# A change to a kernel

A Trainium2 kernel in Tile for eight cores. Each change is traced through the code before it is run; then its result is given, and at the end why.

## The inputs

From the reference program:

~~~python
D_MODEL = 1024
BATCH = 1
SEQ = 512
DEPTH = 1
CHUNK = 64
GMLP_GROUPS = 8
GMLP_GROUP_DIM = 64
GMLP_WIDTH = GMLP_GROUPS * GMLP_GROUP_DIM
GMLP_BLOCK = 128
DIFF_HEADS = 8
DIFF_QK_DIM = 64
DIFF_V_DIM = 2 * DIFF_QK_DIM
DIFF_QK_WIDTH = DIFF_HEADS * 2 * DIFF_QK_DIM
DIFF_WIDTH = DIFF_HEADS * DIFF_V_DIM
Q_BLOCK = 128
N_GROUPS = 4
EXPERTS_PER_GROUP = 8
N_EXPERTS = N_GROUPS * EXPERTS_PER_GROUP
EXPERT_TOPK = 2
EXPERT_HIDDEN = 512
DISPATCH_BLOCK = 256
ALPHA = (2.0 * DEPTH) ** 0.25
BETA = (8.0 * DEPTH) ** -0.25
LN_EPS = 1e-5
RMS_EPS = 1e-5
OFF_U = 0
OFF_V = OFF_U + GMLP_WIDTH
OFF_Q = OFF_V + GMLP_WIDTH
OFF_K = OFF_Q + DIFF_QK_WIDTH
OFF_VAL = OFF_K + DIFF_QK_WIDTH
OFF_GA = OFF_VAL + DIFF_WIDTH
OFF_GB = OFF_GA + D_MODEL
IN_WIDTH = OFF_GB + D_MODEL
kernel_name = 'hybrid_gmlp_diffattn_hmoe_deepnorm'
~~~

The reference program's inputs, by name, type and shape, before any split over the cores:

~~~text
x: bfloat16 [1, 512, 1024]
w_in: bfloat16 [1, 1024, 6144]
b_in: bfloat16 [1, 6144]
sg_ln_g: bfloat16 [1, 512]
sg_ln_b: bfloat16 [1, 512]
sg_w: bfloat16 [1, 8, 128, 128]
sg_b: bfloat16 [1, 8, 128]
w_branch_a: bfloat16 [1, 512, 1024]
lam_q1: bfloat16 [1, 64]
lam_k1: bfloat16 [1, 64]
lam_q2: bfloat16 [1, 64]
lam_k2: bfloat16 [1, 64]
subln_g: bfloat16 [1, 128]
w_branch_b: bfloat16 [1, 1024, 1024]
w_out: bfloat16 [1, 1024, 1024]
ln1_g: bfloat16 [1, 1024]
ln1_b: bfloat16 [1, 1024]
w_group: bfloat16 [1, 1024, 4]
b_group: bfloat16 [1, 4]
w_expert: bfloat16 [1, 1024, 32]
b_expert: bfloat16 [1, 32]
w_gate: bfloat16 [1, 32, 1024, 512]
w_up: bfloat16 [1, 32, 1024, 512]
w_down: bfloat16 [1, 32, 512, 1024]
ln2_g: bfloat16 [1, 1024]
ln2_b: bfloat16 [1, 1024]
~~~

## The kernel

This version passes the check below. Parts that the changes do not touch are left out, as marked.

~~~python
import math
from contextlib import ExitStack, nullcontext
import numpy as np
import concourse.bass as bass
import concourse.tile as tile
from concourse import mybir
from concourse.libnrt import (
    TRN2_NUM_CORES_PER_NODE,
    PhysicalAddress,
    get_dma_mask_from_physical,
    logical_to_physical_core_id,
)
BF = mybir.dt.bfloat16
F32 = mybir.dt.float32
AF = mybir.ActivationFunctionType
OP = mybir.AluOpType
AX = mybir.AxisListType
GROUPS = [list(range(8))]
ALPHA = 2.0 ** 0.25
ALL8 = ("core_a", "core_b", "hbm")
CAP = 64
ROWS = 32
PARTS = [(n, hf) for n in range(2) for hf in range(2)]
ARMS = 4 * TRN2_NUM_CORES_PER_NODE
def input_shard_spec():
    return {
        "sg_ln_g": (None, ALL8),
        "sg_ln_b": (None, ALL8),
# ... lines 29 to 36 left out
    }
def _split(v):
    import ml_dtypes
    hi = float(np.float32(v).astype(ml_dtypes.bfloat16))
    return hi, float(np.float32(v - hi).astype(ml_dtypes.bfloat16))
def _consts():
    p = np.arange(128)
    slopes = np.zeros((8, 128), np.float32)
    alibi = np.zeros((8, 2, 512), np.float32)
    kk = np.arange(512)
    for h in range(8):
        slope = 2.0 ** -(h + 1)
        slopes[h] = slope
        alibi[h, 0] = slope * 64 * (kk // 64)
        alibi[h, 1] = slope * (kk % 64)
    return slopes, alibi
def kernel(tc, ins, outs):
    nc = tc.nc
# ... lines 55 to 60 left out
    dep = mybir.DependencyInfo(mybir.DependencyClass.Sync, mybir.DependencyReason.DATA)
    with tc.sbuf_pool(name="sb", bufs=1) as sb, tc.sbuf_pool(name="wk", bufs=2) as wk, tc.psum_pool(
        name="ps", bufs=1
    ) as ps:
        def gbank(name):
            return ps.tile([128, 512], F32, name=name, tag="g", bufs=6)
        def tbank(name):
            return ps.tile([128, 1024], BF, name=name, tag="tp", bufs=2)
        ident = sb.tile([128, 128], BF, name="ident")
        xt = sb.tile([128, 4, 1024], BF, name="xt", tag="sA")
        x2 = x[0].rearrange("(i p) d -> p i d", p=128)
        for i in range(4):
            nc.sync.dma_start(out=xt[:, i, :], in_=x2[:, i, :])
        ones = sb.tile([128, 128], BF, name="ones")
# ... lines 75 to 80 left out
        actw = sb.tile([128, 2], F32, name="actw")
# ... lines 82 to 86 left out
        wgt = sb.tile([128, 8, 256], BF, name="wgt", tag="sD")
        wqk = sb.tile([128, 8, 2, 128], BF, name="wqk", tag="sE")
        wvv = sb.tile([128, 8, 192], BF, name="wvv", tag="sF")
        wu = sb.tile([128, 8, 64], BF, name="wu", tag="sG")
# ... lines 91 to 98 left out
        brow = sb.tile([1, 768], BF, name="brow")
# ... lines 100 to 107 left out
        rows = sb.tile([1, 704], BF, name="rows")
        roff = {}
        late = []
        off = 0
        for n, ap in (
            ("lam_q1", ins["lam_q1"][:, :]), ("lam_k1", ins["lam_k1"][:, :]),
# ... lines 114 to 117 left out
        ):
            w = ap.shape[1]
            if n in ("sg_b", "b_group", "b_expert"):
                late.append((rows[:, off : off + w], ap))
            else:
                nc.gpsimd.dma_start(out=rows[:, off : off + w], in_=ap)
            roff[n] = (off, off + w)
            off += w
        def row(a, b=None):
            return rows[:, roff[a][0] : roff[b or a][1]]
        qT = [sb.tile([66, 512], BF, name=f"qT{c}") for c in range(2)]
        kT = [sb.tile([66, 512], BF, name=f"kT{c}") for c in range(2)]
# ... lines 130 to 132 left out
        upper = sb.tile([128, 128], BF, name="upper")[:]
# ... lines 134 to 136 left out
        iota1 = sb.tile([128, 64], BF, name="iota1")[:]
# ... lines 138 to 140 left out
        same = sb.tile([128, 8, 16], BF, name="same")
# ... lines 142 to 150 left out
        above = sb.tile([128, 128], BF, name="above")
        nc.gpsimd.tensor_tensor(out=above[:], in0=samef, in1=upper, op=OP.mult)
        twos = sb.tile([64, 128], BF, name="twos")
        nc.gpsimd.memset(twos[:], float(CAP // ROWS))
        sel2 = sb.tile([2, 2, 64], BF, name="sel2")
# ... lines 156 to 160 left out
        fold = sb.tile([128, 112], BF, name="fold")
        nc.gpsimd.tensor_tensor(out=fold[:, 0:64], in0=ident[:, 0:64], in1=ident[:, 64:128], op=OP.add)
        nc.gpsimd.tensor_tensor(out=fold[:, 64:96], in0=fold[:, 0:32], in1=fold[:, 32:64], op=OP.add)
        nc.gpsimd.tensor_tensor(out=fold[:, 96:112], in0=fold[:, 64:80], in1=fold[:, 80:96], op=OP.add)
        selq = sb.tile([128, 4, 64], BF, name="selq")
        nc.gpsimd.memset(selq[:], 0.0)
        for q in range(4):
            nc.gpsimd.tensor_copy(out=selq[:, q, q * 16 : q * 16 + 16], in_=fold[:, 96:112])
        for out, in_ in late:
            nc.gpsimd.dma_start(out=out, in_=in_)
        sgw = sb.tile([128, 128], BF, name="sgw")
        nc.sync.dma_start(out=sgw[:], in_=ins["sg_w"][0, 0])
        slope = sb.tile([128, 1], F32, name="slope")
        nc.sync.dma_start(out=slope[:], in_=slope_d[bass.ds(pid, 1), :].rearrange("a p -> p a"))
        wa = sb.tile([128, 4, 128], BF, name="wa")
        wb = sb.tile([128, 2, 8, 512], BF, name="wb", tag="sH")
        wo = sb.tile([128, 2, 8, 512], BF, name="wo", tag="sI")
        sta = sb.tile([128, 8, 8], F32, name="sta")
        tgr = sb.tile([128, 8, 2, 64], BF, name="tgr")
        sgr = sb.tile([128, 4, 512], BF, name="sgr")
        yar = sb.tile([128, 8, 64], BF, name="yar")
        otr = sb.tile([128, 8, 64], BF, name="otr")
        stack = ExitStack()
        cc = stack.enter_context(
            tc.collective(replica_groups=GROUPS, shared_outs=[sta[:], tgr[:], sgr[:], otr[:], yar[:], wb[:], wo[:]], sems=7)
        )
        lnr = sb.tile([2, 4, 512], BF, name="lnr", tag="sL")
        wr = sb.tile([128, 8, 36], BF, name="wr")
        halfm = sb.tile([128, 128], F32, name="halfmt")
        DEPTH = 6
        queue = []
        def load(out, in_, size=1, depth=DEPTH):
            with tc.issue_after(queue[-1].ins) if queue else nullcontext():
                d = nc.sync.dma_start(out=out, in_=in_)
            if len(queue) >= depth:
                tc.add_manual_dep(d.ins, queue[-depth].ins.name, dep, reason="order")
            queue.extend([d] * size)
        LN = ("ln1_g", "ln1_b", "ln2_g", "ln2_b")
        load(out=wa[:], in_=ins["w_branch_a"][0].rearrange("(p k) c -> p k c", k=4))
        wgr = sb.tile([128, 2, 4, 4], BF, name="wgr")
        wer = sb.tile([128, 2, 4, 32], BF, name="wer")
# ... lines 202 to 206 left out
        def load_half(t, n, q, gate=None):
            half = ins[n][0].rearrange("(k p) c -> p k c", p=128)
            load(
                out=t[:, q, bass.ds(pid % 2 * 4, 4), :], in_=half[:, :, q * 512 : q * 512 + 512], size=4, depth=32
            )
            if gate is not None:
                tc.add_manual_dep(queue[-1].ins, gate.ins.name, dep, reason="order")
        load_half(wb, "w_branch_b", 0)
        wg_t = [sb.tile([128, 8, 512], BF, name=f"wg{e}") for e in range(4)]
        wu_t = [sb.tile([128, 8, 512], BF, name=f"wu{e}") for e in range(2)]
        wd_t = [sb.tile([128, 4, 1024], BF, name=f"wd{e}") for e in range(2)]
        def load_k(t, n, e, ks=range(8), depth=DEPTH):
            for k in ks:
                load(out=t[:, k, :], in_=ins[n][0, e, k * 128 : k * 128 + 128, :], depth=depth)
        PIECES = ((0, 512), (512, 256), (768, 256))
        def load_n(t, e, n):
            off, width = PIECES[n]
            c = slice(off, off + width)
            v = ins["w_down"][0, e].rearrange("(k p) c -> p k c", p=128)
            step = 512 // width
            for k in range(0, 4, step):
                load(out=t[:, k : k + step, c], in_=v[:, k : k + step, c])
        mhalf = sb.tile([128, 4], F32, name="mhalf")
        nc.vector.memset(mhalf[:], -0.5)
        epsr = sb.tile([1, 2, 2], F32, name="epsr")
# ... lines 232 to 235 left out
        def warm(n, data, gate=None):
            bank = gbank("warm")
            for j in range(n):
                mm = nc.tensor.matmul(bank[:, 0 : data.shape[1]], ones, data, start=True, stop=True)
                if j == 0 and gate is not None:
                    tc.add_manual_dep(mm.ins, gate.ins.name, dep, reason="order")
        warm(22, ones)
        xT = sb.tile([128, 8, 512], BF, name="xT", tag="sB")
# ... lines 244 to 250 left out
        val = sb.tile([128, 4, 128], BF, name="val")
        vg = sb.tile([128, 4, 64], F32, name="vg")
        def vals(i2):
            g = gbank(f"vv{i2}")
            for i in (2 * i2, 2 * i2 + 1):
                dst = g[:, (i % 2) * 192 : (i % 2) * 192 + 192]
                for k in range(8):
                    nc.tensor.matmul(
                        dst, xT[:, k, i * 128 : i * 128 + 128], wvv[:, k, :], start=k == 0, stop=False
                    )
                nc.tensor.matmul(dst, ones[0:1, :], brow[:, 512:704], start=False, stop=True)
            gv = g[:, 0:384].rearrange("p (i c) -> p i c", i=2)
            nc.scalar.activation(vg[:, 2 * i2 : 2 * i2 + 2, :], gv[:, :, 128:192], AF.Gelu)
            nc.vector.tensor_copy(out=val[:, 2 * i2 : 2 * i2 + 2, :], in_=gv[:, :, 0:128])
# ... lines 265 to 268 left out
        for j, off in enumerate((0, 128, 256, 384, 704)):
            w = min(128, 768 - off)
            nc.tensor.matmul(bcp[0:w, j : j + 1], brow[:, off : off + w], ones[0:1, 0:1], start=True, stop=True)
        bcol = sb.tile([128, 5], F32, name="bcol")
        nc.vector.tensor_copy(out=bcol[:, 0:4], in_=bcp[:, 0:4])
        nc.vector.tensor_copy(out=bcol[0:64, 4:5], in_=bcp[0:64, 4:5])
        bsc = sb.tile([128, 4], F32, name="bsc")
# ... lines 276 to 280 left out
        uT = sb.tile([64, 512], BF, name="uT")
# ... lines 282 to 285 left out
        lng = sb.tile([128, 2, 64], F32, name="lng")
        nc.scalar.copy(out=lng[:].rearrange("p a c -> p (a c)"), in_=mis[:, 128:256])
        st = sb.tile([128, 2, 4], F32, name="st")
        vsq = sb.tile([128, 4, 64], F32, name="vsq", tag="sM")
# ... lines 290 to 293 left out
        idl = sb.tile([128, 2, 128], BF, name="idl")
        xsel = sb.tile([128, 2, 192], BF, name="xsel")
        hsum = sb.tile([128, 64], F32, name="hsum")
        diffm = sb.tile([128, 128], F32, name="diffm")
# ... lines 298 to 313 left out
        dist = sb.tile([128, 128], F32, name="dist")
        diag = sb.tile([128, 128], BF, name="diag")
        ident_s = sb.tile([128, 128], BF, name="idents")
# ... lines 317 to 327 left out
        cc.wait_inc(cc.sems[0], inc, acquire=[sta[:]])
        lp = sb.tile([1, 2, 64], F32, name="lp")
# ... lines 330 to 332 left out
        le = sb.tile([1, 4], F32, name="le")
# ... lines 334 to 336 left out
        lr = sb.tile([1, 1], F32, name="lr")
        onef = sb.tile([1, 128], F32, name="onef")
        nc.vector.memset(onef[:], 1.0)
        sm = sb.tile([128, 8], F32, name="sm")
        nc.vector.tensor_reduce(out=sm[:], in_=sta[:].rearrange("p r f -> p f r"), axis=AX.X, op=OP.add)
        mu = sb.tile([128, 4], F32, name="mu")
        nc.vector.tensor_scalar(out=mu[:], in0=sm[:, 0:4], scalar1=1.0 / 512, scalar2=None, op0=OP.mult)
        mu2 = sb.tile([128, 4], F32, name="mu2")
        nc.vector.tensor_tensor(out=mu2[:], in0=mu[:], in1=mu[:], op=OP.mult)
        vr = sb.tile([128, 4], F32, name="vr")
# ... lines 347 to 349 left out
        rs = sb.tile([128, 4], F32, name="rs")
# ... lines 351 to 358 left out
        vn = sb.tile([128, 4, 64], F32, name="vn", tag="sN")
# ... lines 360 to 384 left out
        swT = sb.tile([128, 128], BF, name="swT")
# ... lines 386 to 392 left out
        nlam = sb.tile([128, 1], F32, name="nlam")
        with tc.issue_after(k_ins.ins):
            nc.vector.tensor_copy(out=nlam[:], in_=mis2[:, 0:1])
        subc = sb.tile([128, 1], F32, name="subc")
        nc.vector.tensor_scalar(out=subc[:], in0=mis[:, 0:1], scalar1=1.0 - lam_init, scalar2=None, op0=OP.mult)
        vn1 = sb.tile([128, 4, 64], F32, name="vn1")
# ... lines 399 to 401 left out
        vn2 = sb.tile([128, 4, 64], BF, name="vn2")
# ... lines 403 to 431 left out
        def scores(i):
            nk = (i + 1) * 128
            nm = sb.tile([128, 2], F32, name=f"nm{i}")
            l = sb.tile([128, 2], F32, name=f"l{i}")
# ... lines 436 to 448 left out
            for c in range(2):
                e = sb.tile([128, nk], BF, name=f"e{i}{c}")
# ... lines 451 to 453 left out
        def weights(i, es, l):
            nk = (i + 1) * 128
            r = sb.tile([128, 2], F32, name=f"r{i}")
            nc.vector.reciprocal(r[:], l[:])
            dg = wk.tile([128, 2, 128], BF, name="dg")
# ... lines 459 to 469 left out
            ats = wk.tile([128, 512], BF, name="ats")
# ... lines 471 to 475 left out
        oT = sb.tile([128, 512], BF, name="oT")
        r_ins = []
        def values(i, ats):
# ... lines 479 to 484 left out
            ms = sb.tile([128, 1], F32, name=f"ms{i}")
            osq = wk.tile([128, 128], F32, name="osq")
            nc.scalar.activation(osq[:], o[:, 0:128], AF.Square, scale=128.0 ** -0.5, accum_out=ms[:])
            rr = sb.tile([128, 1], F32, name=f"rr{i}")
# ... lines 489 to 491 left out
        def finish(i, o, rr, _):
            on = wk.tile([128, 128], BF, name="on")
            nc.vector.tensor_scalar(out=on[:], in0=o[:, 0:128], scalar1=rr[:], scalar2=None, op0=OP.mult)
            otp = tbank(f"otp{i}")
            t_ins = nc.tensor.transpose(otp[:, 0:128], on[:], ident)
            o_ins = nc.vector.tensor_scalar(
                out=oT[:, i * 128 : i * 128 + 128], in0=otp[:, 0:128], scalar1=subc[:], scalar2=None, op0=OP.mult
            )
            return t_ins, o_ins
        tg = sb.tile([128, 2, 512], BF, name="tg", tag="sK")
        def gates():
            for j in range(2):
                g = gbank(f"gt{j}")
                for k in range(8):
                    nc.tensor.matmul(
                        g[:], wgt[:, k, j * 128 : j * 128 + 128], xT[:, k, :], start=k == 0, stop=k == 7
                    )
                    if k == 7:
                        nc.scalar.activation(tg[:, j, :], g[:], AF.Tanh, bias=bsc[:, j : j + 1], scale=0.5)
                    yield
        gate_steps = gates()
        def gate(n):
            for _ in range(n):
                next(gate_steps, None)
# ... lines 516 to 524 left out
        for i in range(4):
            dst = gm[0:64, i * 128 : i * 128 + 128]
            nc.tensor.matmul(dst, vn2[:, i, :], swT[:], start=True, stop=False)
            nc.tensor.matmul(dst, ones[0:1, 0:64], row("sg_b"), start=False, stop=True)
        sgT = sb.tile([64, 512], BF, name="sgT")
        nc.vector.tensor_tensor(out=sgT[:], in0=uT[:], in1=gm[0:64, :], op=OP.mult)
# ... lines 531 to 533 left out
        cc.wait_inc(cc.sems[2], inc, acquire=[sgr[:]])
# ... lines 535 to 537 left out
        gate(2)
        def send_gates(j):
            return cc.remote_dma_broadcast_einops(
                tgr[:, :, j, :], tg[:, j, :], remote_sem=cc.sems[1], rearrange="R p (S f) -> S p R f"
            )
# ... lines 543 to 551 left out
        t_ins, _ = finish(2, *ov2)
        with tc.issue_after(t_ins.ins):
            ya = gbank("ya")
            for c in range(4):
                ya_mm = nc.tensor.matmul(ya[:], wa[:, c, :], sgr[:, c, :], start=c == 0, stop=c == 3)
        yas = sb.tile([128, 512], BF, name="yas")
        nc.scalar.copy(out=yas[:], in_=ya[:])
        with tc.issue_after(ya_mm.ins):
            finish(1, *ov1)
        last_o, o_ins = finish(0, *ov0)
# ... lines 562 to 564 left out
        cc.wait_inc(cc.sems[3], inc, acquire=[otr[:]])
# ... lines 566 to 568 left out
        cc.wait_inc(cc.sems[4], inc, acquire=[yar[:]])
        inc_g += send_gates(1)
        cc.wait_inc(cc.sems[1], inc_g, acquire=[tgr[:]])
        lnp = {}
        for j, n in enumerate(LN):
            g = gbank("lnb" + n)
            with tc.issue_after(last_o.ins):
                nc.tensor.matmul(g[:], sel2, lnr[:, j, :], start=True, stop=True)
            t = sb.tile([128, 512], BF, name=n + "_t")
            nc.scalar.copy(out=t[:], in_=g[:])
            lnp[n] = t
        stack.close()
        with tc.issue_after(r_ins[-1].ins):
            nc.gpsimd.tensor_copy(out=wr[:, :, 0:4], in_=wgr[:].rearrange("p h c e -> p (h c) e"))
            nc.gpsimd.tensor_copy(out=wr[:, :, 4:36], in_=wer[:].rearrange("p h c e -> p (h c) e"))
        mx = gbank("mx")
        for j in range(2):
            for hf in range(2):
                nc.tensor.matmul(
                    mx[:], xsel[:, j, 64 - hf * 64 : 192 - hf * 64],
                    xt[:, bass.ds(tpid // 2, 1), hf * 512 : hf * 512 + 512].rearrange("p a c -> p (a c)"),
                    start=j + hf == 0, stop=False, skip_group_check=True,
                )
        tgv = tgr[:].rearrange("p r j t -> p (r j t)")
        zT = sb.tile([128, 8, 64], BF, name="zT")
        z1 = sb.tile([128, 512], BF, name="z1", tag="sz0")[:]
        z2 = sb.tile([128, 512], BF, name="z2", tag="sz1")[:]
# ... lines 596 to 600 left out
        for hf in range(2):
            yb = gbank(f"yb{hf}")
            for m in range(4 * hf, 4 * hf + 4):
                for k in range(8):
# ... lines 605 to 607 left out
                    )
            sl = slice(hf * 256, hf * 256 + 256)
            with tc.issue_after(zt_ins.ins) if hf else nullcontext():
                nc.vector.scalar_tensor_tensor(
                    out=z2[:, sl], in0=tgv[:, 512 + hf * 256 : 768 + hf * 256], scalar=1.0, in1=yb[:, 0:256],
# ... lines 613 to 615 left out
        for k in range(8):
            for hf in range(2):
                nc.tensor.matmul(
                    mx[hf * 64 : hf * 64 + 64, :], zT[:, k, :], wo[:, hf, k, :],
                    start=False, stop=k == 7, skip_group_check=True,
                )
        def layer_bank(nm, n):
            pm = gbank(nm + "pm")
            nc.tensor.matmul(pm[:, 0:2], onef[:], epsr[:, n, :], start=True, stop=False, skip_group_check=True)
            return pm
        def layer_stats(bs, nm, pm, root=False):
            mv = sb.tile([128, 2], F32, name=nm + "mv")
            nc.vector.bn_aggr(out=mv[:], in_=bs[:])
            if root:
                nc.tensor.matmul(pm[:, 0:2], halfm[:], mv[:], start=False, stop=True, skip_group_check=True)
                pmean = gbank(nm + "pmean")
                nc.tensor.matmul(pmean[:, 0:1], halfm[:], mv[:, 0:1], start=True, stop=True, skip_group_check=True)
                va = sb.tile([128, 1], F32, name=nm + "va")
                rstd = sb.tile([128, 1], F32, name=nm + "rstd")
                nc.scalar.activation(va[:], pm[:, 0:1], AF.Square, bias=mv[:, 0:1], scale=-1.0)
                nc.scalar.activation(rstd[:], pm[:, 1:2], AF.Sqrt, bias=va[:])
                return pmean, rstd
            nc.tensor.matmul(pm[:, 0:2], halfm[:], mv[:], start=False, stop=True, skip_group_check=True)
            nc.tensor.matmul(pm[:, 2:3], diffm[:], mv[:, 0:1], start=True, stop=True, skip_group_check=True)
            mm = pm
            va = sb.tile([128, 1], F32, name=nm + "va")
            nc.vector.tensor_scalar(
                out=va[:], in0=pm[:, 2:3], scalar1=pm[:, 2:3], scalar2=pm[:, 1:2], op0=OP.mult, op1=OP.add
            )
            rstd = sb.tile([128, 1], F32, name=nm + "rstd")
            nc.gpsimd.tensor_tensor(out=rstd[:], in0=va[:], in1=mhalf[:, 0:1], op=OP.pow)
            return mm, rstd
        def layer_apply(s, gam, bet, out, mean, rstd, pieces, inner=False):
            t = sb.tile([128, 512], F32, name="lnt", tag="lnt")
            w = 512 // pieces
            cols = [slice(n * w, n * w + w) for n in range(pieces)]
            def centre(c):
                return nc.vector.scalar_tensor_tensor(
                    out=t[:, c], in0=s[c.start // 256][:, 0:256] if inner else s[:, c], scalar=mean[:, 0:1], in1=gam[:, c], op0=OP.subtract, op1=OP.mult
                )
            def scale(c):
                return nc.vector.scalar_tensor_tensor(
                    out=out[:, c], in0=t[:, c], scalar=rstd[:], in1=bet[:, c], op0=OP.mult, op1=OP.add
                )
            if inner:
                ahead = centre(cols[0])
                with tc.issue_after(ahead.ins):
                    nc.vector.reciprocal(rstd[:], rstd[:])
                done = scale(cols[0])
                with tc.issue_after(done.ins):
                    centre(cols[1])
                    scale(cols[1])
            else:
                for c in cols:
                    centre(c)
                for c in cols:
                    scale(c)
        hall = sb.tile([128, 4, 1024], BF, name="hall", tag="sA")
        Er = sb.tile([128, 4, 4], F32, name="Er")
        Fr = sb.tile([128, 4, 1], F32, name="Fr")
        rec = sb.tile([128, ROWS // 16, 1024], BF, name="rec")
        mostr = sb.tile([128, 8, 1], F32, name="mostr")
        cc = stack.enter_context(
            tc.collective(replica_groups=GROUPS, shared_outs=[hall[:], Er[:], Fr[:], rec[:], mostr[:]], sems=7)
        )
        hb = sb.tile([128, 512], BF, name="hb")
        pm1 = layer_bank("l1", 0)
        bs1 = sb.tile([128, 6], F32, name="bs1")
        nc.vector.bn_stats(out=bs1[:], in_=mx[:])
        mean, rstd = layer_stats(bs1, "l1", pm1)
        layer_apply(mx, lnp["ln1_g"], lnp["ln1_b"], hb, mean, rstd, 1)
        inc = 0
        for hf in range(2):
            inc += cc.remote_dma_broadcast_einops(
                hall[:, :, hf * 512 : hf * 512 + 512], hb[hf * 64 : hf * 64 + 64, :], remote_sem=cc.sems[0],
                repeat="R (q t) f -> S (R t) q f", sizes={"q": 4},
            )
        cc.wait_inc(cc.sems[0], inc, acquire=[hall[:]])
        htp = tbank("htp")
        for c in range(4):
            nc.tensor.transpose(
                htp[:, c * 128 : c * 128 + 128], hb[:].rearrange("p (j c) -> p c j", c=4)[:, c, :], ident
            )
        hT = sb.tile([128, 4, 128], BF, name="hT")
        nc.vector.tensor_copy(out=hT[:].rearrange("p c t -> p (c t)"), in_=htp[:, 0:512])
        lgp = gbank("lgp")
        for hf in range(2):
            for c in range(4):
                nc.tensor.matmul(
                    lgp[0:64, 0:36], hT[:, c, hf * 64 : hf * 64 + 64], wr[:, hf * 4 + c, :],
                    start=hf == 0 and c == 0, stop=False,
                )
        nc.tensor.matmul(lgp[0:64, 0:36], ones[0:1, 0:64], row("b_group", "b_expert"), start=False, stop=True)
        warm(6, hb[:])
        lg = lgp[0:64, 0:36]
        ngx = sb.tile([64, 1], F32, name="ngx")
        nc.vector.tensor_reduce(out=ngx[:], in_=lg[:, 0:4], axis=AX.X, op=OP.max, negate=True)
        ge = sb.tile([64, 4], F32, name="ge")
        gs = sb.tile([64, 1], F32, name="gs")
        pen = sb.tile([64, 4], F32, name="pen")
        pen_ins = nc.vector.tensor_scalar(out=pen[:], in0=lg[:, 0:4], scalar1=ngx[:], scalar2=0.0, op0=OP.add, op1=OP.is_lt)
        em = sb.tile([64, 32], F32, name="em")
# ... lines 718 to 722 left out
        tc.add_manual_dep(ge_ins.ins, em_ins.ins.name, dep, reason="order")
        nt = sb.tile([64, 1], F32, name="nt")
        nt_ins = nc.vector.tensor_reduce(out=nt[:], in_=em[:], axis=AX.X, op=OP.max, negate=True)
        ee = sb.tile([64, 32], F32, name="ee")
        ee_ins = nc.scalar.activation(ee[:], em[:], AF.Exp, bias=nt[:])
        with tc.issue_after(ee_ins.ins):
            nc.scalar.activation(actw[:, 1:2], ones[:, 0:1], AF.Silu)
        t8 = sb.tile([64, 8], F32, name="t8")
        nc.vector.max(out=t8[:], in_=em[:])
        ek = sb.tile([64, 32], F32, name="ek")
        esum = sb.tile([64, 1], F32, name="esum")
# ... lines 734 to 739 left out
        cc.wait_inc(cc.sems[1], inc, acquire=[Er[:]])
        rinv = sb.tile([64, 1], F32, name="rinv")
        with tc.issue_after(ek_ins.ins):
            nc.vector.tensor_tensor(out=rinv[:], in0=esum[:], in1=gs[:], op=OP.mult)
            w_ins = nc.vector.reciprocal(rinv[:], rinv[:])
# ... lines 745 to 747 left out
        cc.wait_inc(cc.sems[6], inc, acquire=[Fr[:]])
        goes = sb.tile([64, 8], BF, name="goes")
        with tc.issue_after(w_ins.ins):
            nc.vector.tensor_reduce(out=goes[:], in_=ek[:].rearrange("p (s e) -> p s e", e=4), axis=AX.X, op=OP.max)
            nc.vector.tensor_scalar(out=goes[:], in0=goes[:], scalar1=0.0, scalar2=None, op0=OP.is_gt)
# ... lines 753 to 755 left out
        tc.add_manual_dep(queue[first].ins, pen_ins.ins.name, dep, reason="order")
        warm(1, hb[:], ek_ins)
        mk = sb.tile([128, 4, 4], BF, name="mk")
        nc.vector.tensor_scalar(out=mk[:], in0=Er[:], scalar1=0.0, scalar2=None, op0=OP.is_gt)
        pf = gbank("pf")
        pfv = pf[:, 0:16].rearrange("p (q e) -> p q e", q=4)
        nc.tensor.matmul(pfv, upper, mk[:], start=True, stop=False)
        for q in range(3):
            nc.tensor.matmul(
                pfv[:, q + 1 :, :], ones, mk[:, q, :].unsqueeze(1).to_broadcast([128, 3 - q, 4]),
                start=False, stop=q == 2,
            )
        pos = sb.tile([128, 4, 4], BF, name="pos")
        nc.vector.scalar_tensor_tensor(out=pos[:], in0=pfv, scalar=1.0, in1=mk[:], op0=OP.add, op1=OP.mult)
        warm(2, hb[:])
        tot = gbank("tot")
        for q in range(4):
            nc.tensor.matmul(tot[:, 0:4], ones, mk[:, q, :], start=q == 0, stop=q == 3)
        nc.tensor.matmul(tot[:, 4:12], twos[:], goes[:], start=True, stop=True)
        most = sb.tile([128, 1], F32, name="most")
        nc.vector.tensor_reduce(out=most[:], in_=tot[:, 0:12], axis=AX.X, op=OP.max)
        inc = cc.remote_dma_broadcast_einops(mostr[:], most[:], remote_sem=cc.sems[5], repeat="R p f -> S p R f")
        cc.wait_inc(cc.sems[5], inc, acquire=[mostr[:]])
        P01 = sb.tile([128, 16, CAP], BF, name="P01", tag="sF")
        PW = sb.tile([128, 16, CAP], BF, name="PW", tag="sG")
        posf = pos[:].rearrange("p q e -> p (q e)")
        Wr = sb.tile([128, 4, 4], F32, name="Wr")
# ... lines 783 to 790 left out
        posx = sb.tile([128, 16], F32, name="posx")
        with tc.issue_after(p_ins.ins):
            nc.vector.scalar_tensor_tensor(
                out=posx[:].rearrange("p (q e) -> p q e", q=4), in0=pfv, scalar=1.0, in1=mk[:], op0=OP.add, op1=OP.mult
            )
        nc.gpsimd.tensor_tensor(out=Wr[:], in0=Er[:], in1=Fr[:].to_broadcast([128, 4, 4]), op=OP.mult)
        pw_ins = nc.gpsimd.tensor_tensor(
            out=PW[:], in0=P01[:], in1=Wf.unsqueeze(2).to_broadcast([128, 16, CAP]), op=OP.mult
        )
        xeT = sb.tile([128, 8, 256], BF, name="xeT", tag="sD")
# ... lines 801 to 814 left out
        NB = ROWS // 16
        come = sb.tile([128, 4], BF, name="come")
# ... lines 817 to 819 left out
        for q in range(3):
            nc.tensor.matmul(
                pu[:, q + 1 : 4], samef, come[:, q : q + 1].to_broadcast([128, 3 - q]), start=False, stop=q == 2
            )
        nc.tensor.matmul(pu[0:64, 8:16], upper[0:64, 0:64], goes[:], start=True, stop=True)
        pc = sb.tile([128, 4], BF, name="pc")
        nc.vector.scalar_tensor_tensor(out=pc[:], in0=pu[:, 0:4], scalar=1.0, in1=come[:], op0=OP.add, op1=OP.mult)
        pg = sb.tile([64, 8], BF, name="pg")
# ... lines 828 to 830 left out
        oh = sb.tile([128, 4, ROWS], BF, name="oh")
# ... lines 832 to 835 left out
        back = sb.tile([128, 4 * NB, 8, 16], BF, name="back", tag="sL")
        nc.gpsimd.tensor_tensor(
            out=back[:],
            in0=oh[:].rearrange("p q (c t) -> p (q c) t", t=16).unsqueeze(2).to_broadcast([128, 4 * NB, 8, 16]),
            in1=same[:].unsqueeze(1).to_broadcast([128, 4 * NB, 8, 16]), op=OP.mult,
        )
        og = sb.tile([64, NB, 8, 16], BF, name="og", tag="sN")
        nc.vector.tensor_tensor(
            out=og[:],
            in0=iota1[0:64, 0:ROWS].rearrange("p (c t) -> p c t", t=16).unsqueeze(2).to_broadcast([64, NB, 8, 16]),
            in1=pg[:].unsqueeze(1).unsqueeze(3).to_broadcast([64, NB, 8, 16]), op=OP.is_equal,
        )
        PT = sb.tile([128, 2, 4, 128], BF, name="PT", tag="sK")
        PB = sb.tile([128, 2, NB, 128], BF, name="PB", tag="sM")
        mine = sb.tile([128, NB, 64], BF, name="mine")
        wu23 = sb.tile([128, 2, 8, 512], BF, name="wu23", tag="sI")
        wd23 = sb.tile([128, 2, 4, 1024], BF, name="wd23", tag="sH")
# ... lines 853 to 860 left out
        ys = sb.tile([128, 2, 1024], BF, name="ys", tag="sE")
        hhs = []
        for pr in range(2):
            gp = gbank(f"gp{pr}")
            up = gbank(f"up{pr}")
            for a in range(2):
                e = 2 * pr + a
                for dstp, wt in ((gp, wg_t), (up, wu_t)):
                    for m in range(4):
                        off = (a * 4 + m) * 64
                        for k in range(8):
                            nc.tensor.matmul(
                                dstp[:, off : off + 64], wt[e][:, k, m * 128 : m * 128 + 128],
                                xeT[:, k, e * 64 : e * 64 + 64], start=k == 0, stop=k == 7,
                            )
            sl = wk.tile([128, 512], BF, name="sl")
            sl_ins = nc.scalar.activation(sl[:], gp[:], AF.Silu)
            hh = sb.tile([128, 2, 4, 64], BF, name=f"hh{pr}")
            nc.vector.tensor_tensor(out=hh[:].rearrange("p a m s -> p (a m s)"), in0=sl[:], in1=up[:], op=OP.mult)
            hhs.append(hh)
        with tc.issue_after(sl_ins.ins):
            nc.scalar.activation(actw[:, 0:1], ones[:, 0:1], AF.Sqrt)
        ptp = gbank("ptp")
        backv = back[:].rearrange("p (q c) r t -> p q (c r t)", q=4)
        for pr in range(2):
            for q in range(4):
                nc.tensor.matmul(
                    ptp[:, pr * NB * 128 : (pr + 1) * NB * 128], PWv[:, q, pr * 128 : pr * 128 + 128],
                    backv[:, q, :], start=q == 0, stop=q == 3,
                )
        nc.vector.tensor_copy(out=PB[:].rearrange("p a c t -> p (a c t)"), in_=ptp[:, 0 : 2 * NB * 128])
        ogp = tbank("ogp")
        for c in range(NB):
            nc.tensor.transpose(
                ogp[:, c * 64 : c * 64 + 64], og[:, c].rearrange("p r t -> p (r t)"), ident[0:64, 0:64]
            )
        nc.vector.tensor_copy(out=mine[:].rearrange("p c t -> p (c t)"), in_=ogp[:, 0 : NB * 64])
        mosta = sb.tile([128, 1], F32, name="mosta")
        nc.vector.tensor_reduce(out=mosta[0:1, :], in_=mostr[0:1], axis=AX.XY, op=OP.max)
        mosti = sb.tile([128, 1], mybir.dt.int32, name="mosti")
        nc.vector.tensor_copy(out=mosti[0:1, :], in_=mosta[0:1, :])
        part = sb.tile([128, 4, 1024], BF, name="part", tag="sB")
        def down(n, pr):
            off, width = PIECES[n]
            cs = slice(off, off + width)
            yp = gbank(f"yp{pr}{n}")
            for k in range(4):
                for a in range(2):
                    mm = nc.tensor.matmul(
                        yp[a * 64 : a * 64 + 64, 0:width], hhs[pr][:, a, k, :], wd_t[2 * pr + a][:, k, cs],
                        start=k == 0, stop=k == 3,
                    )
            if pr == 0:
                nc.vector.tensor_copy(out=ys[:, pr, cs], in_=yp[:, 0:width])
            else:
                nc.scalar.copy(out=ys[:, pr, cs], in_=yp[:, 0:width])
            return mm
        def combine(n):
            off, width = PIECES[n]
            cs = slice(off, off + width)
            for q in range(NB):
                cp = gbank(f"cp{n}{q}")
                for pr in range(2):
                    nc.tensor.matmul(cp[:, 0:width], PB[:, pr, q, :], ys[:, pr, cs], start=pr == 0, stop=pr == 1)
                if q % 2 == 0:
                    nc.vector.tensor_copy(out=part[:, q, cs], in_=cp[:, 0:width])
                else:
                    nc.scalar.copy(out=part[:, q, cs], in_=cp[:, 0:width])
            inc = cc.remote_dma_broadcast_einops(
                rec[:, 0:NB, cs], part[:, 0:NB, cs], remote_sem=cc.sems[2 + n], rearrange="R (S t) q f -> S (R t) q f"
            )
            if n == 0:
                tc.add_manual_dep(nc.cur_bb.bb.instructions[-1], queue[-4].ins.name, dep, reason="order")
            cc.wait_inc(cc.sems[2 + n], inc, acquire=[rec[:, 0:NB, cs]])
        down(0, 0)
        down(0, 1)
        combine(0)
        down(1, 0)
        down(1, 1)
        ahead = down(2, 0)
        with tc.issue_after(ahead.ins):
            combine(1)
            down(2, 1)
            combine(2)
        stack.close()
        fin = sb.tile([128, 2, 8, 256], BF, name="fin")
        with tc.issue_after(pw_ins.ins):
            nc.gpsimd.memset(fin[:], 0.0)
        ob = sb.tile([128, 512], BF, name="ob")
        ov = outs[0][0].rearrange("(r t) d -> t r d", t=64)
        def tail(cc, tag, pick, rows, blocks):
            acc = [gbank(tag + f"acc{n}") for n in range(2)]
            pm2 = layer_bank(tag + "l2", 1)
            bs2 = sb.tile([128, 2, 6], F32, name=tag + "bs2")
            for n in range(2):
                for j in range(2):
                    nc.tensor.matmul(
                        acc[n][:, 0:256], idl[:, j, :], hb[:, n * 256 : n * 256 + 256],
                        start=j == 0, stop=False, skip_group_check=True,
                    )
            for off in (0, 256, 512, 768):
                hs = slice(off // 512 * 64, off // 512 * 64 + 64)
                for q in range(blocks):
                    nc.tensor.matmul(
                        acc[off // 256 % 2][hs, 0:256], pick[:, q, :], rows[:, q, off : off + 256],
                        start=False, stop=q == blocks - 1, skip_group_check=True,
                    )
            for n in range(2):
                nc.vector.bn_stats(out=bs2[:, n, :], in_=acc[n][:, 0:256])
            mean, rstd = layer_stats(bs2, tag + "l2", pm2, True)
            layer_apply(acc, lnp["ln2_g"], lnp["ln2_b"], ob, mean, rstd, 2, True)
            for arm in tc.SwitchCoreId([mybir.EngineType.Pool, mybir.EngineType.SP, mybir.EngineType.Activation], n=ARMS):
                rank = arm.logical % 8
                phys = [
                    logical_to_physical_core_id(arm.logical - rank + r, arm.node_id_4 & 1, trn_type="TRN2")
                    for r in range(8)
                ]
                to = PhysicalAddress.from_phys(phys[0])
                for n, hf in PARTS if rank else ():
                    pr = slice(hf * 64, hf * 64 + 64)
                    cc.remote_dma(
                        fin[pr, n, rank, :], ob[pr, n * 256 : n * 256 + 256], remote_sem=cc.sems[2 * n + hf],
                        pid=to.pnc, routing_id=to.rid,
                        dma_engine_mask=get_dma_mask_from_physical(phys[rank], phys[0]),
                    )
                if rank == 0:
                    cc.wait_entry_barrier(synchronizes=[fin[:]])
                    total = sum(bin(get_dma_mask_from_physical(p, phys[0])).count("1") for p in phys[1:])
                    for n, hf in PARTS:
                        cc.wait_inc(cc.sems[2 * n + hf], total, acquire=[fin[hf * 64 : hf * 64 + 64, n]])
                    own = ov[:, 0, :].rearrange("t (h n c) -> n h t c", h=2, n=2)
                    nc.sync.dma_start(out=own[0], in_=ob[:, 0:256])
                    nc.gpsimd.dma_start(out=own[1], in_=ob[:, 256:512])
                    for n, hf in PARTS:
                        off = hf * 512 + n * 256
                        eng = nc.sync if hf == 0 else nc.scalar
                        eng.dma_start(out=ov[:, 1:8, off : off + 256], in_=fin[hf * 64 : hf * 64 + 64, n, 1:8])
        count = nc.values_load(mosti[0:1, 0:1], min_val=0, max_val=512)
        with tc.If(count <= CAP, preferred_fallthrough_block=True) as fits:
            with tc.collective(replica_groups=GROUPS, shared_outs=[fin[:]], sems=4) as cc:
                tail(cc, "f", mine, rec, NB)
        with fits.Else():
            nc.vector.memset(part[:], 0.0)
            nc.vector.tensor_scalar(out=posx[:], in0=posx[:], scalar1=float(CAP), scalar2=None, op0=OP.add)
            with tc.For_i(0, 512 // CAP, 1):
                nc.vector.tensor_scalar(out=posx[:], in0=posx[:], scalar1=float(CAP), scalar2=None, op0=OP.subtract)
                nc.vector.tensor_tensor(
                    out=P01[:], in0=iota1.unsqueeze(1).to_broadcast([128, 16, CAP]),
                    in1=posx[:].unsqueeze(2).to_broadcast([128, 16, CAP]), op=OP.is_equal,
                )
                nc.vector.tensor_tensor(
                    out=PW[:], in0=P01[:], in1=Wf.unsqueeze(2).to_broadcast([128, 16, CAP]), op=OP.mult
                )
                for k in range(8):
                    d = gbank(f"od{k}")
                    for q in range(4):
                        nc.tensor.matmul(
                            d[:, 0:256], hall[:, q, k * 128 : k * 128 + 128], P01v[:, q, :], start=q == 0, stop=q == 3
                        )
                    nc.vector.tensor_copy(out=xeT[:, k, :], in_=d[:, 0:256])
                otp = tbank("optp")
                for pr in range(2):
                    for q in range(4):
                        nc.tensor.transpose(
                            otp[:, (pr * 4 + q) * 128 : (pr * 4 + q) * 128 + 128],
                            PWv[:, q, pr * 128 : pr * 128 + 128], ident,
                        )
                nc.vector.tensor_copy(out=PT[:].rearrange("p a q t -> p (a q t)"), in_=otp[:])
                for pr in range(2):
                    gp, up = gbank(f"ogp{pr}"), gbank(f"oup{pr}")
                    for a in range(2):
                        e = 2 * pr + a
                        for dstp, wt in ((gp, wg_t), (up, wu_t)):
                            for k in range(8):
                                nc.tensor.matmul(
                                    dstp[a * 64 : a * 64 + 64, :], xeT[:, k, e * 64 : e * 64 + 64], wt[e][:, k, :],
                                    start=k == 0, stop=k == 7,
                                )
                    sl = wk.tile([128, 512], BF, name="sl")
                    nc.scalar.activation(sl[:], gp[:], AF.Silu)
                    nc.vector.tensor_tensor(out=sl[:], in0=sl[:], in1=up[:], op=OP.mult)
                    htp2 = tbank(f"ohtp{pr}")
                    for m in range(4):
                        nc.tensor.transpose(htp2[:, m * 128 : m * 128 + 128], sl[:, m * 128 : m * 128 + 128], ident)
                    nc.vector.tensor_copy(
                        out=hhs[pr][:].rearrange("p a m s -> p m a s"),
                        in_=htp2[:, 0:512].rearrange("p (m a s) -> p m a s", m=4, a=2),
                    )
                for n in range(2):
                    cs = slice(n * 512, n * 512 + 512)
                    for pr in range(2):
                        yp = gbank(f"oy{pr}{n}")
                        for k in range(4):
                            for a in range(2):
                                nc.tensor.matmul(
                                    yp[a * 64 : a * 64 + 64, :], hhs[pr][:, a, k, :], wd_t[2 * pr + a][:, k, cs],
                                    start=k == 0, stop=k == 3,
                                )
                        nc.vector.tensor_copy(out=ys[:, pr, cs], in_=yp[:])
                    for q in range(4):
                        cp = gbank(f"oc{n}{q}")
                        for pr in range(2):
                            nc.tensor.matmul(cp[:], PT[:, pr, q, :], ys[:, pr, cs], start=pr == 0, stop=pr == 1)
                        nc.vector.tensor_tensor(out=part[:, q, cs], in0=part[:, q, cs], in1=cp[:], op=OP.add)
            rec2 = fin[:].rearrange("p a b c -> p (a b c)").rearrange("p (q c) -> p q c", q=4)
            with tc.collective(replica_groups=GROUPS, shared_outs=[rec2], sems=1) as c2:
                inc = c2.remote_dma_broadcast_einops(
                    rec2, part[:], remote_sem=c2.sems[0], rearrange="R (S t) q f -> S (R t) q f"
                )
                c2.wait_inc(c2.sems[0], inc, acquire=[rec2])
            nc.vector.tensor_copy(out=part[:], in_=rec2)
            with tc.collective(replica_groups=GROUPS, shared_outs=[fin[:]], sems=4) as cc:
                tail(cc, "o", selq, part, 4)
~~~

## The check

Each version is built for the chip and then run in the instruction-level simulator with its race detector on. The run must end, and the outputs must be finite and agree with the reference within bounds. A version can fail by a data race, a semaphore race, a deadlock, NaN or inf, wrong values, a read of memory that it has not written, or a refusal by the build. The simulator fills memory that was never written with NaN and refuses most reads of bytes that still belong to an earlier tile. Tile gives a tile its slot at its first write; tiles of one tag take their slots in the order in which the code first writes them, while other ready work may be reordered; a deadlock over slots is found when the kernel is built. The race detector takes semaphore waits and drains, with what follows from them, as order. Queue order serves between TensorE's matmuls and transposes, except in the row-tile case below; on another engine it does not order a compute instruction's write after an earlier compute instruction's read, whatever the distance. It also counts as data races, when nothing orders them, two engines on one PSUM bank and 32-partition quadrant, reads included; two matmuls from different row tiles of one tiling mode into one bank and quadrant; and two Pool instructions in which different Q7 cores both read or both write the same 16 partitions, the cores being counted from each operand's start partition. A wait on an engine's compute instruction covers its earlier compute instructions. Most reads of SBUF or PSUM bytes last written under another tensor's name are refused, padding included.

## Change 1, to the kernel above

~~~diff
--- before.py
+++ after.py
@@ -64,6 +64,8 @@
     ) as ps:
         def gbank(name):
             return ps.tile([128, 512], F32, name=name, tag="g", bufs=6)
+        def lbank(name):
+            return ps.tile([128, 512], F32, name=name, tag="tp", bufs=2)
         def tbank(name):
             return ps.tile([128, 1024], BF, name=name, tag="tp", bufs=2)
         ident = sb.tile([128, 128], BF, name="ident")
@@ -619,10 +621,8 @@
                     mx[hf * 64 : hf * 64 + 64, :], zT[:, k, :], wo[:, hf, k, :],
                     start=False, stop=k == 7, skip_group_check=True,
                 )
-        def layer_bank(nm, n):
-            pm = gbank(nm + "pm")
+        def layer_bank(pm, n):
             nc.tensor.matmul(pm[:, 0:2], onef[:], epsr[:, n, :], start=True, stop=False, skip_group_check=True)
-            return pm
         def layer_stats(bs, nm, pm, root=False):
             mv = sb.tile([128, 2], F32, name=nm + "mv")
             nc.vector.bn_aggr(out=mv[:], in_=bs[:])
@@ -679,7 +679,8 @@
             tc.collective(replica_groups=GROUPS, shared_outs=[hall[:], Er[:], Fr[:], rec[:], mostr[:]], sems=7)
         )
         hb = sb.tile([128, 512], BF, name="hb")
-        pm1 = layer_bank("l1", 0)
+        pm1 = gbank("l1pm")
+        layer_bank(pm1, 0)
         bs1 = sb.tile([128, 6], F32, name="bs1")
         nc.vector.bn_stats(out=bs1[:], in_=mx[:])
         mean, rstd = layer_stats(bs1, "l1", pm1)
@@ -932,6 +933,24 @@
             if n == 0:
                 tc.add_manual_dep(nc.cur_bb.bb.instructions[-1], queue[-4].ins.name, dep, reason="order")
             cc.wait_inc(cc.sems[2 + n], inc, acquire=[rec[:, 0:NB, cs]])
+        def residual():
+            layer_bank(pm2, 1)
+            for n in range(2):
+                for j in range(2):
+                    nc.tensor.matmul(
+                        acc[n][:, 0:256], idl[:, j, :], hb[:, n * 256 : n * 256 + 256],
+                        start=j == 0, stop=False, skip_group_check=True,
+                    )
+        def fold(pick, rows, blocks, offs):
+            for off in offs:
+                hs = slice(off // 512 * 64, off // 512 * 64 + 64)
+                for q in range(blocks):
+                    nc.tensor.matmul(
+                        acc[off // 256 % 2][hs, 0:256], pick[:, q, :], rows[:, q, off : off + 256],
+                        start=False, stop=q == blocks - 1, skip_group_check=True,
+                    )
+                if off == 512:
+                    nc.vector.bn_stats(out=bs2[:, 0, :], in_=acc[0][:, 0:256])
         down(0, 0)
         down(0, 1)
         combine(0)
@@ -940,33 +959,22 @@
         ahead = down(2, 0)
         with tc.issue_after(ahead.ins):
             combine(1)
-            down(2, 1)
-            combine(2)
+            last = down(2, 1)
+            with tc.issue_after(last.ins):
+                acc = [gbank(f"acc{n}") for n in range(2)]
+                pm2 = gbank("l2pm")
+                bs2 = sb.tile([128, 2, 6], F32, name="bs2")
+                residual()
+                combine(2)
+                fold(mine, rec, NB, (0, 256, 512))
         stack.close()
         fin = sb.tile([128, 2, 8, 256], BF, name="fin")
         with tc.issue_after(pw_ins.ins):
             nc.gpsimd.memset(fin[:], 0.0)
         ob = sb.tile([128, 512], BF, name="ob")
         ov = outs[0][0].rearrange("(r t) d -> t r d", t=64)
-        def tail(cc, tag, pick, rows, blocks):
-            acc = [gbank(tag + f"acc{n}") for n in range(2)]
-            pm2 = layer_bank(tag + "l2", 1)
-            bs2 = sb.tile([128, 2, 6], F32, name=tag + "bs2")
-            for n in range(2):
-                for j in range(2):
-                    nc.tensor.matmul(
-                        acc[n][:, 0:256], idl[:, j, :], hb[:, n * 256 : n * 256 + 256],
-                        start=j == 0, stop=False, skip_group_check=True,
-                    )
-            for off in (0, 256, 512, 768):
-                hs = slice(off // 512 * 64, off // 512 * 64 + 64)
-                for q in range(blocks):
-                    nc.tensor.matmul(
-                        acc[off // 256 % 2][hs, 0:256], pick[:, q, :], rows[:, q, off : off + 256],
-                        start=False, stop=q == blocks - 1, skip_group_check=True,
-                    )
-            for n in range(2):
-                nc.vector.bn_stats(out=bs2[:, n, :], in_=acc[n][:, 0:256])
+        def tail(cc, tag):
+            nc.vector.bn_stats(out=bs2[:, 1, :], in_=acc[1][:, 0:256])
             mean, rstd = layer_stats(bs2, tag + "l2", pm2, True)
             layer_apply(acc, lnp["ln2_g"], lnp["ln2_b"], ob, mean, rstd, 2, True)
             for arm in tc.SwitchCoreId([mybir.EngineType.Pool, mybir.EngineType.SP, mybir.EngineType.Activation], n=ARMS):
@@ -998,7 +1006,8 @@
         count = nc.values_load(mosti[0:1, 0:1], min_val=0, max_val=512)
         with tc.If(count <= CAP, preferred_fallthrough_block=True) as fits:
             with tc.collective(replica_groups=GROUPS, shared_outs=[fin[:]], sems=4) as cc:
-                tail(cc, "f", mine, rec, NB)
+                fold(mine, rec, NB, (768,))
+                tail(cc, "f")
         with fits.Else():
             nc.vector.memset(part[:], 0.0)
             nc.vector.tensor_scalar(out=posx[:], in0=posx[:], scalar1=float(CAP), scalar2=None, op0=OP.add)
@@ -1012,7 +1021,7 @@
                     out=PW[:], in0=P01[:], in1=Wf.unsqueeze(2).to_broadcast([128, 16, CAP]), op=OP.mult
                 )
                 for k in range(8):
-                    d = gbank(f"od{k}")
+                    d = lbank(f"od{k}")
                     for q in range(4):
                         nc.tensor.matmul(
                             d[:, 0:256], hall[:, q, k * 128 : k * 128 + 128], P01v[:, q, :], start=q == 0, stop=q == 3
@@ -1027,7 +1036,7 @@
                         )
                 nc.vector.tensor_copy(out=PT[:].rearrange("p a q t -> p (a q t)"), in_=otp[:])
                 for pr in range(2):
-                    gp, up = gbank(f"ogp{pr}"), gbank(f"oup{pr}")
+                    gp, up = lbank(f"ogp{pr}"), lbank(f"oup{pr}")
                     for a in range(2):
                         e = 2 * pr + a
                         for dstp, wt in ((gp, wg_t), (up, wu_t)):
@@ -1049,7 +1058,7 @@
                 for n in range(2):
                     cs = slice(n * 512, n * 512 + 512)
                     for pr in range(2):
-                        yp = gbank(f"oy{pr}{n}")
+                        yp = lbank(f"oy{pr}{n}")
                         for k in range(4):
                             for a in range(2):
                                 nc.tensor.matmul(
@@ -1058,7 +1067,7 @@
                                 )
                         nc.vector.tensor_copy(out=ys[:, pr, cs], in_=yp[:])
                     for q in range(4):
-                        cp = gbank(f"oc{n}{q}")
+                        cp = lbank(f"oc{n}{q}")
                         for pr in range(2):
                             nc.tensor.matmul(cp[:], PT[:, pr, q, :], ys[:, pr, cs], start=pr == 0, stop=pr == 1)
                         nc.vector.tensor_tensor(out=part[:, q, cs], in0=part[:, q, cs], in1=cp[:], op=OP.add)
@@ -1070,4 +1079,6 @@
                 c2.wait_inc(c2.sems[0], inc, acquire=[rec2])
             nc.vector.tensor_copy(out=part[:], in_=rec2)
             with tc.collective(replica_groups=GROUPS, shared_outs=[fin[:]], sems=4) as cc:
-                tail(cc, "o", selq, part, 4)
+                residual()
+                fold(selq, part, 4, (0, 256, 512, 768))
+                tail(cc, "o")
~~~

### Trace

1. The hunks, in order.
- `lbank`: a new [128, 512] F32 helper on tag "tp" with `bufs=2`.
- `layer_bank(pm, n)`: takes its bank instead of allocating it. The call for `pm1` does `gbank("l1pm")` first.
- `residual()` and `fold(pick, rows, blocks, offs)`: old tail matmuls on `acc`, `pm2`, `hb`, `idl`. `fold` adds `bn_stats` of `acc[0]` after offset 512.
- After `down(2, 1)`: `acc` (two "g" banks), `pm2` (one) and `bs2` are made once, `residual()` runs, then `combine(2)`, then `fold(mine, rec, NB, (0, 256, 512))`, all before `stack.close()`.
- `tail(cc, tag)`: loses its accumulation, keeps `bn_stats` of `acc[1]`.
- If: `fold(..., (768,))`, then `tail`.
- Else: five `gbank` sites become `lbank`. `residual()` and a full `fold` precede `tail`.

2. Does the name `fold` destroy a tile still needed? `fold = sb.tile([128, 112], ...)` has its printed uses in the `selq` setup, long before the def. After the def no line is left out, and the remaining calls mean the function. Its parameter `rows` is local, so `row()` still closes over the row tile.

3. Do the "g" slots run out? There are six. First writes near the end run: yp02, cp10, cp11, yp12, pm2, acc0, acc1, cp20, cp21. `residual` writes pm2 first, then acc0 and acc1. From there three slots stay held. yp02, cp10, cp11 and yp12 are each evacuated by a copy that needs no later "g" tile. cp20 and cp21 take two of the other three slots, and `pmean` in `tail` takes one after their copies. The peak need is 3 + 2 or 3 + 1. Earlier long-lived banks, `mx`, `pf`, `ptp`, have their last printed reads before this. No cycle arises.

4. Does "tp" suffice in the Else loop? A tile is 1024 × 2 B or 512 × 4 B, 2048 B either way, one bank. So PSUM stays at 6 + 2 = 8 banks.
- First trip: d0 and d1 take both slots. d2 waits for the copy of d0 to `xeT`, and so on to d7.
- `optp` takes d6's slot, gp takes d7's, up waits for the copy of `optp` to `PT`.
- The pr=0 `htp2` needs gp or up freed. Silu reads gp into `sl`, and the multiply reads up; neither needs `htp2`.
- pr=1: gp takes the other slot, and up waits for the copy of `htp2` to `hhs[0]`.
- oy00, oy10, then four oc tiles each have one copy or add as reader.

The middle trip and the eighth repeat this. No tile waits for one that is written later.

5. Is any reused "tp" byte read unwritten? d writes and reads columns 0:256. gp and up are filled by a=0 and a=1 over all 512 columns. oy fills both 64-partition halves. oc writes 512. `htp2` reads only its written 0:512. `optp` writes eight 128-column blocks and reads 1024. Each read is covered under its own name.

6. Is `rec` read before peers deliver it? `fold` reads offsets 0 and 256, inside piece 0 = (0, 512), and 512, inside piece 1 = (512, 256). The code has `cc.wait_inc(cc.sems[2 + n], inc, acquire=[rec[:, 0:NB, cs]])` for both, traced before `fold`. Offset 768 lies in piece 2 and is read after `combine(2)`'s wait and the close. Reading before `stack.close()` needs the acquire, and it is there. Peers may still write piece 2 while columns 0:768 are read, but those are disjoint bytes.

7. Can the PE block the exchange it waits for? If `fold` were issued ahead of the cp2 matmuls, the PE would wait for pieces 0 and 1 from all cores. Those come from `combine(0)` and `combine(1)`, which on each core need nothing from `fold`. Both `combine` calls' matmuls feed their sends without a peer's later data. No ring of waits closes.

8. Values in the If path. `residual` starts each bank over 128 partitions and columns 0:256 with j=0 and adds j=1. Offset 0 adds to acc0 partitions 0:64, 256 to acc1 0:64, 512 to acc0 64:128. So acc0 is complete, and `bn_stats` into `bs2[:, 0, :]` comes at the right time. Offset 768 adds to acc1 64:128, and `tail` fills `bs2[:, 1, :]`. No start=True touches these banks in between, and the Trainium skill's PSUM page says the written bits change only by TensorE work, so the split over the branch keeps accumulating.

9. Values in the Else path. acc0 and acc1 already hold the fast partial sums. `residual()` repeats `start=j == 0` and pm2's `start=True`, so both are overwritten and the bits cleared over the bank and all quadrants. Then four offsets with `selq`, K=128, and `part` give the full sums; `bs2[:, 0, :]` is rewritten at 512. Nothing stale survives.

10. PSUM conflicts: `bn_stats` on acc0 is VectorE, while the following PE write is to acc1, another bank, or in the Else to acc0 after a tracked read. Tile serialises two engines on a bank of one tensor. Row tiles: the K=1 `onef` matmul and K=128 `halfm` matmul share pm2 exactly as `pm1` does, both from partition 0, and the reading activations follow them; acc takes only K=128 matmuls from partition 0.

11. Operands: `bn_stats` reads one PSUM input on VectorE. `bs2`, once per branch, is now one tile, so SBUF does not grow. `hb`, `idl`, `epsr`, `mine` are used before this point or written in earlier code (the lines filling `idl` and `epsr` are left out). `layer_apply` reads `acc` twice; the tiles live to the last accessor. The old waits of `tail` on `fin` remain.

12. Forecast: no fault was found. The riskiest new access is the read of `rec` inside the open collective, closed by the per-piece `acquire` in `combine`. The residual risk is the builder's handling of PSUM tiles kept live across If and loop. The version should pass.

Verdict before the run: it passes the check (chance of passing: 83 in 100).

### Result

The version passed the check.

## Why change 1 passed

A near version deadlocked:

~~~text
concourse.bass_interp.DeadlockException: Deadlock detected!
Tile od0_7072 (needed by I-7057, BassTileLoopBlock from kernel.py::1015) is waiting for a slot of tag 'g' of pool 'ps' (bufs=6); only 3 of that tag's slots are held (by facc0_4494, facc1_4495, fl2pm_4496), but this control-flow block can't start until as many are free as its body uses.
If the tiles on a line above must be live at the same time, raise bufs= for their tag or give some of them another tag.
Core 0, ins I-7290, InstRemoteDMABroadcastHostgenTriggerAnt from kernel.py::1077 deadlocked waiting for instruction I-7275, InstTensorTensor from kernel.py::1074 to complete in instruction I-7290
[cut]
~~~

From that version to this one (the hunks that bear on the fault; 6 others are left out):

~~~diff
--- before.py
+++ after.py
@@ -65,4 +65,6 @@
         def gbank(name):
             return ps.tile([128, 512], F32, name=name, tag="g", bufs=6)
+        def lbank(name):
+            return ps.tile([128, 512], F32, name=name, tag="tp", bufs=2)
         def tbank(name):
             return ps.tile([128, 1024], BF, name=name, tag="tp", bufs=2)
@@ -965,7 +962,10 @@
             last = down(2, 1)
             with tc.issue_after(last.ins):
-                state = residual("f")
+                acc = [gbank(f"acc{n}") for n in range(2)]
+                pm2 = gbank("l2pm")
+                bs2 = sb.tile([128, 2, 6], F32, name="bs2")
+                residual()
                 combine(2)
-                fold(state, mine, rec, NB, (0, 256, 512))
+                fold(mine, rec, NB, (0, 256, 512))
         stack.close()
         fin = sb.tile([128, 2, 8, 256], BF, name="fin")
@@ -1023,5 +1022,5 @@
                 )
                 for k in range(8):
-                    d = gbank(f"od{k}")
+                    d = lbank(f"od{k}")
                     for q in range(4):
                         nc.tensor.matmul(
@@ -1038,5 +1037,5 @@
                 nc.vector.tensor_copy(out=PT[:].rearrange("p a q t -> p (a q t)"), in_=otp[:])
                 for pr in range(2):
-                    gp, up = gbank(f"ogp{pr}"), gbank(f"oup{pr}")
+                    gp, up = lbank(f"ogp{pr}"), lbank(f"oup{pr}")
                     for a in range(2):
                         e = 2 * pr + a
@@ -1060,5 +1059,5 @@
                     cs = slice(n * 512, n * 512 + 512)
                     for pr in range(2):
-                        yp = gbank(f"oy{pr}{n}")
+                        yp = lbank(f"oy{pr}{n}")
                         for k in range(4):
                             for a in range(2):
@@ -1069,5 +1068,5 @@
                         nc.vector.tensor_copy(out=ys[:, pr, cs], in_=yp[:])
                     for q in range(4):
-                        cp = gbank(f"oc{n}{q}")
+                        cp = lbank(f"oc{n}{q}")
                         for pr in range(2):
                             nc.tensor.matmul(cp[:], PT[:, pr, q, :], ys[:, pr, cs], start=pr == 0, stop=pr == 1)
@@ -1081,5 +1080,5 @@
             nc.vector.tensor_copy(out=part[:], in_=rec2)
             with tc.collective(replica_groups=GROUPS, shared_outs=[fin[:]], sems=4) as cc:
-                again = residual("o")
-                fold(again, selq, part, 4, (0, 256, 512, 768))
-                tail(cc, "o", again)
+                residual()
+                fold(selq, part, 4, (0, 256, 512, 768))
+                tail(cc, "o")
~~~

The place most likely to break was the slot count of tag "g" once the loop in `fits.Else()` runs while `acc` and `pm2` are still held. Those three banks are first written by `residual()` ahead of the If and read in `tail`, so they hold 3 of 6 slots across the whole loop.

The near version shows the result: its loop body took `d`, `gp`, `up`, `yp` and `cp` from `gbank`. The build reported that od0 waited on tag 'g' while "only 3 of that tag's slots are held (by facc0_4494, facc1_4495, fl2pm_4496), but this control-flow block can't start until as many are free as its body uses." The message states the deciding rule for this loop, whose body uses none of the three held tiles: it needs its body's slots free at entry.

Here the line that keeps it right is `return ps.tile([128, 512], F32, name=name, tag="tp", bufs=2)` in `lbank`. Every PSUM tile of the loop now comes from "tp", whose two slots nothing holds at entry in the printed lines, and the body uses no "g" slot.

The Else branch also reuses `acc`, `pm2` and `bs2` instead of allocating an "o" set; `start=j == 0` in `residual()` and `start=True` in the `layer_bank` that it calls start the sums again. That this second difference was needed is not run.

On a chip. No chip run of this version is shown, and a pass in the simulator leaves that open.

The trace in hindsight. The forecast was right. Steps 3 and 4 decided it, by showing three "g" banks held and the loop's PSUM tiles all on "tp". Step 4 tested slots tile by tile; the message adds that a block whose body uses none of the held tiles waits at entry for as many slots as its body uses, and two "tp" slots meet that.

Step 10's "acc takes only K=128 matmuls from partition 0" is about row tiles, and as such it holds: `mine` is `[128, NB, 64]`, so K=128, and the operands start at partition 0. Only the output, `[hs, 0:256]`, starts at partition 64 for offsets 512 and 768, which leaves the row tile unchanged.

Steps 8, 9 and 11 lean on the left-out fills of `idl` and `epsr`. The pass settles step 12's doubt over tiles live across If and loop.

To carry over. When PSUM tiles become live across an If or a loop whose body uses none of them, count the tag's slots still free at the block's entry against what its body uses, besides checking tile by tile.
